# A change to a kernel

A Trainium2 kernel in raw Bass. Each change is traced through the code before it is run; then its result is given, and at the end why.

## The inputs

From the reference program:

~~~python
D_MODEL = 1024
BATCH = 1
SEQ = 1024
DEPTH = 1
DEC_BATCH = 8
DEC_SEQ = 16
PAST_LEN = 1024
CHUNK = 64
Q_BLOCK = 2 * CHUNK
N_HEADS = 16
HEAD_DIM = D_MODEL // N_HEADS
ATT_W = N_HEADS * HEAD_DIM
D_RNN = D_MODEL
RNN_BLOCKS = 16
RNN_BW = D_RNN // RNN_BLOCKS
CONV_W = 4
RG_C = 8.0
D_FF = ((8 * D_MODEL // 3 + 255) // 256) * 256
N_BRANCH = 2
N_MOD = 9
MACARON_W = 0.5
EPS = 1e-6
FGT_BIAS_INIT = 3.0
IN_COLS = 2 * D_RNN + 3 * ATT_W + N_HEADS + N_BRANCH * D_MODEL
IN_SPLITS = (D_RNN, 2 * D_RNN, 2 * D_RNN + ATT_W, 2 * D_RNN + 2 * ATT_W, 2 * D_RNN + 3 * ATT_W, 2 * D_RNN + 3 * ATT_W + N_HEADS, 2 * D_RNN + 3 * ATT_W + N_HEADS + D_MODEL)
kernel_name = 'hybrid_rglru_fox_macaron_stream_step'
~~~

The reference program's inputs, by name, type and shape:

~~~text
x_prompt: float32 [1, 1024, 1024]
x_sample: float32 [8, 16, 1024]
cache_k: float32 [1, 8, 1024, 16, 64]
cache_v: float32 [1, 8, 1024, 16, 64]
cache_logf: float32 [1, 8, 1024, 16]
state_conv: float32 [1, 8, 3, 1024]
state_rglru: float32 [1, 8, 1024]
c_prompt: float32 [1, 1024]
c_sample: float32 [8, 1024]
w_ada: float32 [1, 1024, 9216]
b_ada: float32 [1, 9216]
ffn1_norm: float32 [1, 1024]
ffn1_w1: float32 [1, 1024, 2816]
ffn1_w3: float32 [1, 1024, 2816]
ffn1_w2: float32 [1, 2816, 1024]
mix_norm: float32 [1, 1024]
w_in: float32 [1, 1024, 7184]
b_fgt: float32 [1, 16]
conv_w: float32 [1, 4, 1024]
conv_b: float32 [1, 1024]
rg_wa: float32 [1, 16, 64, 64]
rg_ba: float32 [1, 1024]
rg_wx: float32 [1, 16, 64, 64]
rg_bx: float32 [1, 1024]
rg_lam: float32 [1, 1024]
w_br_rnn: float32 [1, 1024, 1024]
w_br_att: float32 [1, 1024, 1024]
w_out: float32 [1, 1024, 1024]
ffn2_norm: float32 [1, 1024]
ffn2_w1: float32 [1, 1024, 2816]
ffn2_w3: float32 [1, 1024, 2816]
ffn2_w2: float32 [1, 2816, 1024]
final_norm: float32 [1024]
w_ada_f: float32 [1024, 2048]
b_ada_f: float32 [2048]
~~~

## The kernel

This version passes the check below. Parts that the changes do not touch are left out, as marked.

~~~python
import numpy as np
from contextlib import ExitStack
import concourse.bass as bass
from concourse import mybir
F32 = mybir.dt.float32
F32R = mybir.dt.float32r
ALU = mybir.AluOpType
ACT = mybir.ActivationFunctionType
AX = mybir.AxisListType
D = 1024
TP, SB, ST = 1024, 8, 16
TS = SB * ST
T = TP + TS
PAST = 1024
H, HD = 16, 64
KT = D // 128
CH = 384
# ... lines 18 to 21 left out
NMOD = 11
NSEQ = 1 + SB
# ... lines 24 to 26 left out
CREDIT = 4
ds = bass.ds
def tokens_of(chunk):
    return slice(chunk * CH, (chunk + 1) * CH)
def build(nc, a, o):
    with ExitStack() as ctx:
        program(nc, ctx, a, o)
def program(nc, ctx, a, o):
    def sb(stack, name, shape, dt=F32):
        return stack.enter_context(nc.sbuf_tensor(name, shape, dt))
    S = {}
    def sem(name):
        if name not in S:
            S[name] = ctx.enter_context(nc.semaphore(name))
# ... lines 41 to 46 stand in the diff
    w_hi = [sb(ctx, f"w_hi{n}", [128, 2048], F32R) for n in range(2)]
    w_lo = [sb(ctx, f"w_lo{n}", [128, 2048], F32R) for n in range(2)]
    mods = sb(ctx, "mods", [128, NMOD, KT, NSEQ])
# ... lines 50 to 56 stand in the diff
    states = sb(ctx, "states", [128, KT, 36])
    sp4 = sb(ctx, "sp4", [128, KT])
    lam_t = [sb(ctx, f"lam_t{n}", [128, KT]) for n in range(4)]
    past_last = sb(ctx, "past_last", [128, 1])
    tiny_col = sb(ctx, "tiny_col", [128, 1])
    wait_mark = sb(ctx, "wait_mark", [1, 2])
    b_fgt_col = sb(ctx, "b_fgt_col", [H, 1])
    wfl_hi = sb(ctx, "wfl_hi", [128, KT, H], F32R)
    wfl_lo = sb(ctx, "wfl_lo", [128, KT, H], F32R)
    new_logf = sb(ctx, "new_logf", [128, ST])
    new_f = sb(ctx, "new_f", [128, ST])
    ident_r = sb(ctx, "ident_r", [128, 128], F32R)
    causal_r = sb(ctx, "causal_r", [128, 128], F32R)
    pick_r = sb(ctx, "pick_r", [ST, 128], F32R)
    G_FFN1, G_MIX, G_FFN2, G_FINAL, G_CONVW, G_CONVB, G_BA, G_BX, G_LAM = (
        88, 96, 104, 112, 120, 152, 160, 168, 176)
    set2 = ExitStack()
    w_hi.append(sb(set2, "w_hi2", [128, 2048], F32R))
    w_lo.append(sb(set2, "w_lo2", [128, 2048], F32R))
    xs = ExitStack()
    x = sb(xs, "x", [128, KT, T])
    setup = ExitStack()
# ... lines 79 to 86 stand in the diff
    past_rows = sb(setup, "past_rows", [128, PAST // 128, SB * H])
    setup.close()
    normf = ExitStack()
    xn = [sb(normf, f"xn{n}", [128, KT, CH]) for n in range(2)]
    inv = sb(normf, "inv", [128, CH])
    normf.close()
    ffnf = ExitStack()
# ... lines 94 to 106 left out
    st = [sb(projf, f"st{n}", [128, T]) for n in range(2)]
# ... lines 108 to 152 left out
    satf.close()
    zf = ExitStack()
    zt = [sb(zf, f"z{n}", [128, T]) for n in range(3)]
    gb_t = [sb(zf, "gb_t0", [128, CH])]
    zpad = sb(zf, "zpad", [128, 4096 - 3 * T - CH])
    x2 = sb(zf, "x_again", [128, KT, T])
# ... lines 159 to 180 stand in the diff
    OUT_RAWS = (BRA_RAWS[0] + 2, BRA_RAWS[1] + 2)
    FFN2_RAWS = (OUT_RAWS[0] + 2, OUT_RAWS[1] + 2)
    def load_block(eng, block, slot, source):
        raw, ago, _, _ = slot
        eng.wait_ge(sem("w_lo_done"), block - ago + 1 + CREDIT)
        eng.dma_start(w_raw[raw][:].rearrange("p (k n) -> p k n", n=source.shape[-1]), source).then_inc(
            sem(f"w_raw_loaded{raw}"), 16)
    def split_hi(eng, block, slot, loads_before):
        raw, _, st, ago = slot
        eng.wait_ge(sem(f"w_raw_loaded{raw}"), 16 * (loads_before + 1))
        eng.wait_ge(sem("w_used"), block - ago + 1 + CREDIT)
        eng.activation(w_hi[st][:], w_raw[raw][:], ACT.Copy).then_inc(sem("w_hi_done"), 1)
    def split_lo(eng, block, slot):
        raw, _, st, _ = slot
        eng.wait_ge(sem("w_hi_done"), block + 1)
        eng.tensor_tensor(w_lo[st][:], w_raw[raw][:], w_hi[st][:].bitcast(F32), ALU.subtract).then_inc(
            sem("w_lo_done"), 1)
    def wait_block(eng, block):
        eng.wait_ge(sem("w_lo_done"), block + 1 + CREDIT)
    def mm3(eng, out, whi, wlo, ahi, alo, first, last, opens=None):
# ... lines 201 to 203 left out
        eng.matmul(out, whi, alo, start=False, stop=False)
        return eng.matmul(out, wlo, ahi, start=False, stop=last)
    def wcols(st, tile):
        h = w_hi[st][:].rearrange("p (k n) -> p k n", n=256)
        l = w_lo[st][:].rearrange("p (k n) -> p k n", n=256)
# ... lines 209 to 214 stand in the diff
        return nc.dram_tensor(name, shape, F32, kind="Internal").ap()
    x_dram = scratch("x_spill", [128, KT * T])
    q_dram, k_dram, a_dram, ga_dram, gb_dram, z1_dram = (
        scratch(name, [D, T]) for name in ("q_t", "k_t", "a_t", "gate_a_t", "gate_b_t", "z1_t"))
    bias_dram = scratch("prompt_bias", [H, TP])
    past_dram = scratch("sample_bias", [SB * H, PAST + ST])
    COL_XR, COL_GR, COL_Q, COL_K, COL_V, COL_FL = (D * n for n in range(6))
    COL_GA, COL_GB = COL_FL + H, COL_FL + H + D
    def minus_sums(eng, out, logf, initial):
        return eng.tensor_tensor_scan(out, ones[0:out.shape[0], 0:1].to_broadcast(list(out.shape)), logf, initial,
# ... lines 225 to 229 left out
    def log1p_vector(eng, tiles, name, e_ready):
# ... lines 231 to 233 left out
        eng.tensor_scalar(u, e, 1.0, None, ALU.add).then_inc(dve, 1)
        eng.wait_ge(dve, 1)
        eng.tensor_scalar(d, u, -1.0, None, ALU.add).then_inc(dve, 1)
# ... lines 237 to 239 left out
        eng.tensor_tensor(d, d, flag, ALU.add).then_inc(dve, 1)
# ... lines 241 to 243 left out
        eng.tensor_tensor(u, u, flag, ALU.add).then_inc(dve, 1)
# ... lines 245 to 249 left out
    def setup_sync(eng):
        for n in range(2):
            rows = (["b_ada", "b_ada_f"], ["ffn1_norm", "mix_norm", "ffn2_norm", "final_norm", "conv_w",
                                           "conv_b", "rg_ba", "rg_bx", "rg_lam"])[n]
            at = 0
            for name in rows:
# ... lines 256 to 258 left out
                     3: lambda v: v.rearrange("l w (r c) -> (l w r) c", c=128)}[len(v.shape)](v)
                eng.dma_start(vec_rows[n][at:at + v.shape[0], :], v).then_inc(sem("vec_loaded"), 16)
                at += v.shape[0]
# ... lines 262 to 273 stand in the diff
            eng.dma_start(state_rows[1 + n][:], conv_src[96 * n:96 * n + 96, :]).then_inc(sem("state_loaded"), 16)
        eng.dma_start(wfl_raw[:], kview(a["w_in"][0])[:, :, COL_FL:COL_FL + H]).then_inc(sem("fl_loaded"), 16)
# ... lines 276 to 290 stand in the diff
        eng.sem_inc(sem("ri_moved"), 2)
        for n in range(2):
            eng.sem_inc(sem(f"tok_stored{n}"), 16)
            eng.sem_inc(sem(f"st_stored{n}"), 16)
            eng.sem_inc(sem(f"a_stored{n}"), 16)
# ... lines 296 to 302 stand in the diff
        eng.wait_ge(sem("const"), CONSTS + 2)
        eng.activation(causal_r[:], mask_f[:], ACT.Copy).then_inc(sem("const_split"), 1)
        eng.wait_ge(sem("const"), CONSTS + 4)
        eng.activation(pick_r[:], mask_f[0:ST, :], ACT.Copy).then_inc(sem("const_split"), 1)
        eng.wait_ge(sem("fl_loaded"), 32)
        eng.activation(wfl_hi[:], wfl_raw[:], ACT.Copy).then_inc(sem("const_split"), 1)
        eng.wait_ge(sem("params_ready"), 1)
        eng.activation(lam_t[0][:], params[:, G_LAM:G_LAM + KT], ACT.Abs).then_inc(sem("lam_act"), 1)
# ... lines 311 to 333 stand in the diff
                          pattern=[[-1, 128]], channel_multiplier=1).then_inc(sem("const"), 1)
        eng.wait_ge(sem("const_split"), 2)
        eng.memset(mask_f[0:ST, :], 0.0).then_inc(sem("const"), 1)
        eng.wait_ge(sem("const"), CONSTS + 3)
# ... lines 338 to 350 stand in the diff
        eng.transpose(ps[6][:, 88:184], vec_rows[1][:], ident[0:96, 0:96]).then_inc(sem("setup_turned"), 1)
        eng.wait_ge(sem("c_act"), 1)
        for k in range(KT):
            last = eng.transpose(ps[4][:, NSEQ * k:NSEQ * k + NSEQ], c_rows[:, 128 * k:128 * k + 128],
                                 ident[0:NSEQ, 0:NSEQ])
        last.then_inc(sem("setup_turned"), 1)
        def turn_x(slot, tile, loads):
            eng.wait_ge(sem(f"x_rows_loaded{slot}"), 16 * loads)
            for half in range(2):
                eng.wait_ge(sem("x_moved"), tile * 2 + half + 1)
                for k in range(4):
# ... lines 362 to 370 stand in the diff
        for n in range(2):
            last = eng.transpose(ps[7][:, 64 + 96 * n:160 + 96 * n], state_rows[1 + n][:], ident[0:96, 0:96])
        last.then_inc(sem("states_turned"), 1)
        eng.wait_ge(sem("past_loaded"), 16 * SB)
        for half in range(2):
            eng.wait_ge(sem("bank7_moved"), half + 1)
# ... lines 377 to 403 stand in the diff
        for name in ("u_free", "y_free"):
# ... lines 405 to 421 stand in the diff
        eng.tensor_copy(conv_state[:], ps[7][:, 64:256]).then_inc(sem("bank7_moved"), 1)
        past_f = past_rows[:].rearrange("p k n -> p (k n)")
        for half in range(2):
            eng.wait_ge(sem("states_turned"), half + 2)
            eng.wait_ge(sem("bank7_moved"), half + 1)
            minus_sums(eng, past_f[:, 512 * half:512 * half + 512], ps[7], past_f[:, 511:512] if half else 0.0).then_inc(sem("bank7_moved"), 1)
        eng.wait_ge(sem("bank7_moved"), 3)
# ... lines 429 to 431 left out
        eng.tensor_tensor(wfl_lo[:], wfl_raw[:], wfl_hi[:].bitcast(F32), ALU.subtract).then_inc(sem("fl_w_lo"), 1)
        log1p_vector(eng, [t[:] for t in lam_t], "lam", 2)
        eng.tensor_scalar(lam_t[1][:], params[:, G_LAM:G_LAM + KT], -1.0, 0.0, ALU.mult, ALU.max).then_inc(sem("lam_dve"), 1)
        eng.wait_ge(sem("lam_dve"), LOG1P_STEPS + 1)
# ... lines 436 to 451 stand in the diff
                                     ALU.add, ALU.mult).then_inc(sem("mod_final"), 1)
        for m, half in ((2, 0.5), (5, 1.0), (8, 0.5)):
            eng.tensor_scalar(mods[:, m], mods[:, m], 1.0, half, ALU.add, ALU.mult).then_inc(sem("mod_final"), 1)
    def seq_bc(mod, k0=0, k1=KT):
        return mods[:, mod, k0:k1, 1:NSEQ].unsqueeze(3).to_broadcast([128, k1 - k0, SB, ST])
# ... lines 457 to 459 left out
            eng.wait_ge(sem("sq_ready"), g + 1)
# ... lines 461 to 465 left out
    def norm_scalar(eng, n, x_ready):
        for c in range(NC):
# ... lines 468 to 472 left out
            eng.activation(xn[c % 2][:], x[:, :, tokens_of(c)], ACT.Square).then_inc(sem("sq_ready"), 1)
# ... lines 474 to 476 left out
    def norm_hi(eng, g, c):
# ... lines 478 to 480 left out
        eng.activation(inv[:], ps[6 + c % 2][:, 0:CH], ACT.Sqrt, scale=1.0 / D, bias=eps_col[:]).then_inc(sem("rms_ready"), 1)
        eng.wait_ge(sem("h_ready"), g + 1)
        eng.activation(acts_hi[:, :, tokens_of(c)], xn[c % 2][:], ACT.Copy).then_inc(sem("h_hi"), 1)
    def norm_vector(eng, n):
        mod = (0, 3, 6)[n]
        if n == 0:
            eng.wait_ge(sem("mod_final"), 7)
        for c in range(NC):
# ... lines 489 to 498 left out
            eng.tensor_tensor(acts_lo[:, :, tokens_of(c)], h[:], acts_hi[:, :, tokens_of(c)].bitcast(F32),
                              ALU.subtract).then_inc(sem("h_lo"), 1)
# ... lines 501 to 521 left out
    def ffn_tensor(eng, f):
        block0 = (B_FFN1, B_FFN2)[f]
        with eng.Fori(0, FF_PAIRS) as i:
            it = f * FF_PAIRS + i
            for c in range(NC):
                for t in range(2):
                    n = 2 * c + t
                    g = it * 6 + n
                    eng.wait_ge(sem("u_free"), g - 2 + 1 + CREDIT)
# ... lines 531 to 534 left out
                    for which, bank in ((0, 2 * (n % 2)), (1, 2 * (n % 2) + 1)):
                        whi, wlo = wcols(FFN_SLOTS[which][2], t)
                        for k in range(KT):
                            opens = sem("w_used") if (n, which, k) == (0, 0, 0) else None
                            last = mm3(eng, ps[bank][:, 0:CH], whi[k], wlo[k], acts_hi[:, k, tokens_of(c)],
                                       acts_lo[:, k, tokens_of(c)], k == 0, k == KT - 1, opens)
                        if (n, which) == (5, 0):
                            last.then_inc(sem("w_used"), 1)
# ... lines 543 to 546 left out
            for c in range(NC):
                eng.wait_ge(sem("u_lo_done"), it * 6 + 2 * c + 2)
                for d in range(KT):
                    eng.wait_ge(sem("y_free"), it * 24 + c * 8 + d - 4 + 1 + CREDIT)
                    for t in range(2):
                        opens = sem("w_used") if (c, d, t) == (0, 0, 0) else None
# ... lines 553 to 556 left out
    def ffn_scalar(eng, f):
        block0, raws = ((B_FFN1, FFN1_RAWS), (B_FFN2, FFN2_RAWS))[f]
        eng.wait_ge(sem("h_lo"), NC * (0, 2)[f] + NC)
        with eng.Fori(0, FF_PAIRS) as i:
# ... lines 561 to 564 left out
            for n in range(6):
# ... lines 566 to 568 left out
                eng.wait_ge(sem("u_free"), g - 2 + 1 + CREDIT)
                eng.activation(gated[n % 2][:], ps[2 * (n % 2)][:, 0:CH], ACT.Silu).then_inc(sem("gated_ready"), 1)
                eng.wait_ge(sem("u_free"), g + 1 + CREDIT)
                eng.activation(u_hi[:, t, tokens_of(c)], u_f[n % 2][:], ACT.Copy).then_inc(sem("u_hi_done"), 1)
    def ffn_gpsimd(eng, f):
        block0 = (B_FFN1, B_FFN2)[f]
        with eng.Fori(0, FF_PAIRS) as i:
# ... lines 576 to 578 left out
            for n in range(6):
                c, t = n // 2, n % 2
                eng.wait_ge(sem("u_hi_done"), it * 6 + n + 1)
                eng.tensor_tensor(u_lo[:, t, tokens_of(c)], u_f[n % 2][:], u_hi[:, t, tokens_of(c)].bitcast(F32),
                                  ALU.subtract).then_inc(sem("u_lo_done"), 1)
# ... lines 584 to 606 left out
        last = eng.scalar_tensor_tensor(xt[:, d, t0:t0 + cp], bank[:, 0:cp], mods[:, gate, d, 0:1],
                                        xt[:, d, t0:t0 + cp], ALU.mult, ALU.add)
# ... lines 609 to 616 left out
            eng.wait_ge(sem("sq_ready"), g + 1)
# ... lines 618 to 638 left out
            eng.activation(xf[:], x[:, :, tokens_of(c)], ACT.Square).then_inc(sem("sq_ready"), 1)
# ... lines 640 to 743 left out
                                   sem("w_used") if (n, k) == (0, 0) else None)
# ... lines 745 to 768 left out
    def proj_scalar(eng):
# ... lines 770 to 781 left out
        def body(i, first):
            for j in range(7):
                for n in range(6):
# ... lines 785 to 790 left out
                    bank = ps[n][:, 0:CH]
# ... lines 792 to 804 left out
                    else:
# ... lines 806 to 810 left out
                        if c == NC - 1 and j != V:
                            eng.wait_ge(sem("proj_free"), g + 1 + 6)
                            dst = {Q: q_dram, K: k_dram, GA: ga_dram, GB: gb_dram}[j]
                            eng.dma_start(dst[ds(tile * 128, 128), :], st[t][:]).then_inc(sem(f"st_stored{t}"), 16)
# ... lines 815 to 823 left out
                    if (j, n) == (GA, 0):
                        for u in range(2):
                            eng.wait_ge(sem("rnn_done"), i * 2 + u + 1 + 2)
                            eng.dma_start(a_dram[ds(i * 256 + u * 128, 128), :], gl[u][:]).then_inc(sem(f"a_stored{u}"), 16)
# ... lines 828 to 830 left out
    def move_tokens(eng, i, j, n):
# ... lines 832 to 834 left out
        slot = n % 2
        eng.wait_ge(sem("tok_turned"), e + 1)
        eng.wait_ge(sem(f"tok_stored{slot}"), ((i * 2 + which) * 4 + TOK_BEFORE[n] + 1) * 16)
        eng.activation(tok[slot][:], ps[6 + slot][:, 0:CH].rearrange("p (m d) -> p m d", m=3), ACT.Copy).then_inc(sem("tok_moved"), 1)
# ... lines 839 to 843 left out
        eng.dma_start(prompt[:, 3 * c:3 * c + m1, cols], tok[slot][:, 0:m1, :]).then_inc(sem(f"tok_stored{slot}"), 16)
        if c == NC - 1:
            sample = o[name + "_sample"][0].rearrange("s t h d -> (s t) (h d)")
            eng.dma_start(sample[:, cols], tok[slot][:, 2, :]).then_inc(sem(f"tok_stored{slot}"), 16)
# ... lines 848 to 861 left out
    def forget_out(eng):
        eng.wait_ge(sem("bias_ready"), 1)
        eng.dma_start(bias_dram, rt[0][0:H, 0:TP]).then_inc(sem("bias_stored"), 16)
        eng.wait_ge(sem("lft_ready"), 1)
        eng.dma_start(o["logf_prompt"][0, 0].rearrange("(m p) h -> p m h", p=128), lft[:, 0:TP // 128, :]).then_inc(sem("logf_stored"), 16)
        eng.dma_start(o["logf_sample"][0].rearrange("s t h -> (s t) h"), lft[:, TP // 128, :]).then_inc(sem("logf_stored"), 16)
# ... lines 868 to 872 left out
    class Steps:
        def __init__(self, eng, name, base):
            self.eng, self.sem, self.base, self.n = eng, sem(name), base, 0
# ... lines 876 to 878 left out
        def settle(self):
            self.eng.wait_ge(self.sem, self.base + self.n)
    RNN_STEPS = 2 * 21
    def proj_vector(eng):
        eng.sem_inc(sem("rnn_done"), 2)
# ... lines 884 to 889 left out
        eng.tensor_tensor(it[1][0:H, :], it[1][0:H, :], rt[0][0:H, :], ALU.subtract).then_inc(sem("fl_done"), 1)
        eng.wait_ge(sem("fl_done"), 1)
        minus_sums(eng, rt[0][0:H, 0:TP], it[1][0:H, 0:TP], 0.0).then_inc(sem("bias_ready"), 1)
        def body(i, first):
# ... lines 894 to 920 left out
            for t in range(2):
# ... lines 922 to 944 left out
                eng.tensor_copy(states[:, ds(tile, 1), 28:36], xc[t][:, TP + ST - 1:T:ST].unsqueeze(1)).then_inc(sem("states_ready"), 1)
# ... lines 946 to 949 left out
        with eng.Fori(1, N_IT) as i:
            body(i, False)
    G_BRR = 42 * N_IT
    def brr_sync(eng):
# ... lines 954 to 956 left out
        w = kview(a["w_br_rnn"][0])
        def gate_in(j, t):
            if j == 0:
# ... lines 960 to 966 stand in the diff
        load_block(eng, B_BRR, BRR_SLOTS[0], w[:, :, 0:256])
        gate_in(0, 0)
        gate_in(0, 1)
        load_block(eng, B_BRR + 1, BRR_SLOTS[1], w[:, :, 256:512])
        for j in range(4):
            if j < 2:
                load_block(eng, B_BRR + j + 2, BRR_SLOTS[j + 2], w[:, :, 256 * j + 512:256 * j + 768])
# ... lines 974 to 981 left out
        eng.dma_start(past_dram[:, PAST:PAST + ST], new_f[:]).then_inc(sem("past_stored"), 16)
# ... lines 983 to 987 left out
    def brr_tensor(eng):
        for j in range(4):
            for n in range(6):
# ... lines 991 to 1001 left out
                for k in range(KT):
                    last = mm3(eng, ps[n][:, 0:CH], whi[k], wlo[k], acts_hi[:, k, tokens_of(c)],
                               acts_lo[:, k, tokens_of(c)], k == 0, k == KT - 1,
                               sem("w_used") if (n, k) == (0, 0) else None)
# ... lines 1006 to 1013 left out
            if j == 2:
                eng.wait_ge(sem("lf16_loaded"), 16)
                eng.wait_ge(sem("state_out_ready"), 2)
                eng.transpose(ps[6][:, 0:ST], lf16[:], ident[0:ST, 0:ST]).then_inc(sem("lf16_turned"), 1)
    def brr_scalar(eng):
        eng.wait_ge(sem("a_loaded"), 16)
        eng.wait_ge(sem("proj_full"), G_BRR)
        for c in range(NC):
            eng.activation(acts_hi[:, :, tokens_of(c)], a_stage[:, :, tokens_of(c)], ACT.Copy).then_inc(sem("a_hi"), 1)
# ... lines 1023 to 1026 left out
        for half in range(2):
            eng.activation(state_out[:, 512 * half:512 * half + 512], ps[6 + half][0:36, :], ACT.Copy).then_inc(sem("state_out_ready"), 1)
    def brr_gpsimd(eng):
        for j in range(1, 4):
            split_lo(eng, B_BRR + j, BRR_SLOTS[j])
    def brr_vector(eng):
        for c in range(NC):
            eng.wait_ge(sem("a_hi"), c + 1)
            eng.tensor_tensor(acts_lo[:, :, tokens_of(c)], a_stage[:, :, tokens_of(c)],
                              acts_hi[:, :, tokens_of(c)].bitcast(F32), ALU.subtract).then_inc(sem("a_lo"), 1)
        for j in range(4):
            for n in range(6):
# ... lines 1039 to 1045 stand in the diff
                eng.tensor_copy(new_logf[:], ps[6][:, 0:ST]).then_inc(sem("lf16_moved"), 1)
                eng.wait_ge(sem("lf16_moved"), 1)
                minus_sums(eng, new_f[:], new_logf[:], past_last[:]).then_inc(sem("new_f_ready"), 1)
    PAIRS = H // 2
    STEPS = 16
    def att_sync(eng):
# ... lines 1052 to 1055 left out
        eng.wait_ge(sem("past_stored"), 32)
        v_rows = o["v_prompt"][0, 0].rearrange("(m p) h d -> p m (h d)", p=128)
        with eng.Fori(0, PAIRS) as i:
            for hh in range(2):
                hd = i * 2 + hh
                eng.wait_ge(sem("pa_split"), hd + 1)
                for half in range(2):
                    rows = slice(64 * half, 64 * half + 64)
                    eng.dma_start(kf[rows, :], k_dram[ds(i * 128 + hh * 64, 64), 0:TP]).then_inc(sem("kq_loaded"), 16)
                    eng.dma_start(qf[rows, :], q_dram[ds(i * 128 + hh * 64, 64), 0:TP]).then_inc(sem("kq_loaded"), 16)
                eng.wait_ge(sem("pa_max"), i * 16 + 8 * hh + 8)
                eng.dma_start(kbias[hh][:], bias_dram[ds(hd, 1), :].to_broadcast([128, TP])).then_inc(sem(f"kbias_loaded{hh}"), 16)
                eng.wait_ge(sem("pa_pv"), i * 16 + 8 * hh + 8)
                eng.dma_start(vh[hh][:], v_rows[:, :, ds(hd * 64, 64)]).then_inc(sem(f"vh_loaded{hh}"), 16)
    def att_tensor(eng):
        eng.sem_inc(sem("pa_s"), 16)
        eng.sem_inc(sem("pa_pv"), 16)
# ... lines 1073 to 1138 left out
    def att_scalar(eng):
        eng.sem_inc(sem("pa_c4"), 1)
# ... lines 1141 to 1162 left out
    def att_gpsimd(eng):
        eng.sem_inc(sem("pa_split"), 1)
        def body(i, hh):
            hd = i * 2 + hh
            eng.wait_ge(sem("pa_hi"), hd + 1)
            eng.tensor_tensor(k_lo[hh][:], kf[:], k_hi[hh][:].bitcast(F32), ALU.subtract).then_inc(sem("pa_k_lo"), 1)
            eng.wait_ge(sem("pa_k_lo"), hd + 1)
            low = slice(64, 128)
            eng.tensor_tensor(q_hl[hh][low, :], qf[low, :], q_hl[hh][low, :].bitcast(F32), ALU.subtract).then_inc(sem("pa_split"), 1)
# ... lines 1172 to 1174 left out
    def att_vector(eng):
        eng.sem_inc(sem("pa_max"), 16)
        eng.sem_inc(sem("pa_c5"), 1)
        eng.sem_inc(sem("pa_out"), 2)
        eng.sem_inc(sem("pa_turned_in"), 1)
        with eng.Fori(0, PAIRS) as i:
            def maxima(k):
# ... lines 1182 to 1188 left out
                eng.tensor_tensor_reduce(pr[k % 4][:, 0:keys], psum[:, 1024 * (k % 2):1024 * (k % 2) + keys],
                                         kbias[hh][:, 0:keys], 1.0, -3e38, ALU.add, ALU.max, st_[:, 0:1]).then_inc(sem("pa_max"), 1)
# ... lines 1191 to 1215 left out
            for bk in range(2):
                cols = slice(512 * bk, 512 * bk + 512)
                hi = acts_hi[:, ds(i, 1), cols].rearrange("p o t -> p (o t)")
                lo = acts_lo[:, ds(i, 1), cols].rearrange("p o t -> p (o t)")
# ... lines 1220 to 1255 left out
    def sat_tensor(eng):
# ... lines 1257 to 1259 left out
        def scores(b, g):
            u = b * 2 + g
            base = 1536 * g
# ... lines 1263 to 1286 left out
        def finish(b, g):
            u = b * 2 + g
            base = 1536 * g
# ... lines 1290 to 1313 left out
    def sat_scalar(eng):
        eng.sem_inc(sem("sa_kev6"), 1)
        def stage(vb, vg, ub, ug):
# ... lines 1317 to 1327 left out
            if ub is not None:
                u = ub * 2 + ug
                base = 1536 * ug
# ... lines 1331 to 1334 left out
                eng.activation(spT[0:ST, NEWK, :], psum[0:ST, base + 1024:base + 1152], ACT.Copy).then_inc(sem("sa_pe2"), 1)
# ... lines 1336 to 1341 left out
    def sat_vector(eng):
        eng.sem_inc(sem("sa_kev7"), 1)
        eng.sem_inc(sem("sa_out"), 2)
# ... lines 1345 to 1347 left out
        def stage(vb, vg, ub, ug):
            for p in range(4):
# ... lines 1350 to 1358 left out
                if p == 0:
                    eng.wait_ge(sem("sa_sc"), u * 4 + 4 + 5)
                    eng.memset(wait_mark[:, 1:2], 0.0)
                    eng.tensor_tensor_reduce(sp[ug][:], psum[:, 1536 * ug:1536 * ug + PAST + ST], sp[ug][:], 1.0, -3e38,
                                             ALU.add, ALU.max, s_[:, 0:1]).then_inc(sem("sa_max"), 1)
# ... lines 1364 to 1370 left out
            if ub is not None:
                u = ub * 2 + ug
                base = 1536 * ug
                eng.wait_ge(sem("sa_pt1"), u + 1)
                eng.wait_ge(sem("sa_pv"), u + 2)
                eng.tensor_copy(spT[:, 4:8, :], psum[:, base + 512:base + 1024].rearrange("p (k n) -> p k n", k=4)).then_inc(sem("sa_pe1"), 1)
# ... lines 1377 to 1398 left out
    def merge_loads_ahead(eng):
        for j in range(2):
            load_block(eng, B_BRA + j, PAIR_SLOTS[j], pair_block("w_br_att")(j))
    def merge_sync(eng):
        eng.wait_ge(sem("sa_out"), UNITS + 2)
        def gate(q):
# ... lines 1405 to 1411 stand in the diff
            eng.dma_start(zt[d][:], z1_dram[128 * d:128 * d + 128, :]).then_inc(sem("z1_loaded"), 16)
        load_block(eng, B_BRA + 2, PAIR_SLOTS[0], pair_block("w_br_att")(2))
        eng.dma_start(x[:].rearrange("p k t -> p (k t)"), x_dram).then_inc(sem("x_again"), 16)
        for q in range(2, 24):
            gate(q)
            if q == 6:
                load_block(eng, B_BRA + 3, PAIR_SLOTS[1], pair_block("w_br_att")(3))
            if q in (12, 18):
                j = q // 6 - 2
                load_block(eng, B_OUT + j, PAIR_SLOTS[j], pair_block("w_out")(j))
        for j in (2, 3):
            load_block(eng, B_OUT + j, PAIR_SLOTS[j % 2], pair_block("w_out")(j))
    def merge_tensor(eng):
        for block0, base, done in ((B_BRA, 0, "m_free"), (B_OUT, 24, "o_free")):
            for j in range(4):
                for n in range(6):
# ... lines 1428 to 1440 left out
                    for k in range(KT):
                        last = mm3(eng, ps[n][:, 0:CH], whi[k], wlo[k], acts_hi[:, k, tokens_of(c)],
                                   acts_lo[:, k, tokens_of(c)], k == 0, k == KT - 1,
                                   sem("w_used") if (n, k) == (0, 0) else None)
# ... lines 1445 to 1448 left out
    def merge_scalar(eng):
# ... lines 1450 to 1454 left out
        for c in range(NC):
            for d in range(KT):
                eng.activation(acts_hi[:, d, tokens_of(c)], zt[d][:, tokens_of(c)], ACT.Copy).then_inc(sem("z_hi"), 1)
        for j in range(1, 4):
            pair_split(eng, B_OUT, j)
    def merge_gpsimd(eng):
        for j in range(1, 4):
            split_lo(eng, B_BRA + j, PAIR_SLOTS[j % 2])
        for j in range(4):
            split_lo(eng, B_OUT + j, PAIR_SLOTS[j % 2])
    def merge_vector(eng):
        for q in range(24):
# ... lines 1467 to 1473 stand in the diff
            eng.wait_ge(sem("m_step"), q + 1)
            z_ = zt[tile][:, tokens_of(c)]
            eng.tensor_tensor(z_, z_, gb_t[q % 2][:], ALU.add).then_inc(sem("m_free"), 1)
        for c in range(NC):
            for d in range(KT):
                eng.wait_ge(sem("z_hi"), 8 * c + d + 1)
                eng.tensor_tensor(acts_lo[:, d, tokens_of(c)], zt[d][:, tokens_of(c)],
                                  acts_hi[:, d, tokens_of(c)].bitcast(F32), ALU.subtract).then_inc(sem("z_lo"), 1)
        eng.wait_ge(sem("x_again"), 16)
        for q in range(24):
            d, c, n = q // 3, q % 3, q % 6
            eng.wait_ge(sem("m_full"), 24 + q + 1)
            add_gated(eng, ps[n], x, d, c, 5, "o_free", FF_PAIRS * KT + d)
    def x_set_up(eng):
        eng.wait_ge(sem("x_moved"), 2 * (T // 128) + CREDIT)
        eng.wait_ge(sem("mod_final"), 7)
    def x_after_ffn1(eng):
        eng.wait_ge(sem("y_free"), FF_PAIRS * 24 + CREDIT)
    def x_after_mixer(eng):
        eng.wait_ge(sem("o_free"), 24)
    block = ctx.enter_context(nc.Block())
    @block.sync
# ... lines 1496 to 1581 left out
~~~

## The check

Each version is built for the chip and then run in the instruction-level simulator with its race detector on. The run must end, and the outputs must be finite and agree with the reference within bounds. A version can fail by a data race, a semaphore race, a deadlock, NaN or inf, wrong values, a read of memory that it has not written, or a refusal by the build. The simulator fills memory that was never written with NaN and refuses most reads of bytes that still belong to an earlier tile. The race detector takes semaphore waits and drains, with what follows from them, as order. Queue order serves between TensorE's matmuls and transposes, except in the row-tile case below; on another engine it does not order a compute instruction's write after an earlier compute instruction's read, whatever the distance. It also counts as data races, when nothing orders them, two engines on one PSUM bank and 32-partition quadrant, reads included; two matmuls from different row tiles of one tiling mode into one bank and quadrant; and two Pool instructions in which different Q7 cores both read or both write the same 16 partitions, the cores being counted from each operand's start partition. A wait on an engine's compute instruction covers its earlier compute instructions. Most reads of SBUF or PSUM bytes last written under another tensor's name are refused, padding included.

## Change 1, to the kernel above

~~~diff
--- before.py
+++ after.py
@@ -41,6 +41,9 @@
         return S[name]
     psum = ctx.enter_context(nc.psum_tensor("psum", [128, 8 * 512], F32))
     ps = [psum[:, 512 * n:512 * n + 512] for n in range(8)]
+    adaf = ExitStack()
+    ada_w = [sb(adaf, f"ada_w{n}", [128, KT, 512]) for n in range(4)]
+    adaf.close()
     acts_hi = sb(ctx, "acts_hi", [128, KT, T], F32R)
     acts_lo = sb(ctx, "acts_lo", [128, KT, T], F32R)
     w_raw = [sb(ctx, f"w_raw{n}", [128, 2048]) for n in range(2)]
@@ -50,7 +53,6 @@
     params = sb(ctx, "params", [128, 88 + 96])
     ident = sb(ctx, "ident", [128, 128])
     ones = sb(ctx, "ones", [128, 128])
-    sum_rows = sb(ctx, "sum_rows", [2 * NSEQ, NSEQ])
     eps_col = sb(ctx, "eps_col", [128, 1])
     conv_state = sb(ctx, "conv_state", [128, SB * 3 * KT])
     h0 = sb(ctx, "h0", [128, SB * KT])
@@ -79,8 +81,8 @@
     x_rows = [sb(setup, f"x_rows{n}", [128, D]) for n in range(2)]
     vec_rows = [sb(setup, "vec_rows0", [88, 128]), sb(setup, "vec_rows1", [96, 128])]
     c_rows = sb(setup, "c_rows", [NSEQ, D])
-    cT = sb(setup, "cT", [128, KT, 2 * NSEQ], F32R)
-    mod_rows = [sb(setup, f"mod_rows{n}", [2 * NSEQ, 256]) for n in range(2)]
+    cT = sb(setup, "cT", [128, KT, NSEQ])
+    mod_rows = [sb(setup, f"mod_rows{n}", [NSEQ, 512]) for n in range(2)]
     state_rows = [sb(setup, "h0_rows", [SB * KT, 128])] + [sb(setup, f"conv_rows{n}", [96, 128]) for n in range(2)]
     wfl_raw = sb(setup, "wfl_raw", [128, KT, H])
     mask_f = sb(setup, "mask_f", [128, 128])
@@ -159,22 +161,20 @@
     zt += [sb(zf, f"z{n}", [128, T]) for n in range(3, KT)]
     gb_t.append(sb(zf, "gb_t1", [128, CH]))
     zf.close()
+    CONSTS = 4
     NORMS_BEFORE = 3
-    N_ADA = 4 * NMOD
-    B_FFN1 = N_ADA
+    B_FFN1 = 0
     B_PROJ = B_FFN1 + 3 * FF_PAIRS
     N_PROJ = 28
     B_BRR = B_PROJ + N_PROJ
     B_BRA = B_BRR + 4
     B_OUT = B_BRA + 4
     B_FFN2 = B_OUT + 4
-    ADA_SLOTS = [(0, 2, 0, 2), (1, 2, 1, 2)]
     FFN_SLOTS = [(0, 1, 2, 3), (1, 2, 0, 3), (0, 2, 1, 3)]
     PROJ_SLOTS = [(0, 1, 2, 3), (1, 2, 0, 2), (0, 2, 1, 3), (1, 2, 2, 3), (0, 2, 0, 3), (1, 2, 1, 3), (0, 2, 0, 2)]
     BRR_SLOTS = [(0, 1, 2, 3), (1, 2, 1, 3), (0, 2, 0, 3), (1, 2, 1, 2)]
     PAIR_SLOTS = [(0, 2, 0, 2), (1, 2, 1, 2)]
-    ADA_RAWS = (0, 0)
-    FFN1_RAWS = (N_ADA // 2, N_ADA // 2)
+    FFN1_RAWS = (0, 0)
     PROJ_RAWS = (FFN1_RAWS[0] + 2 * FF_PAIRS, FFN1_RAWS[1] + FF_PAIRS)
     BRR_RAWS = (PROJ_RAWS[0] + 16, PROJ_RAWS[1] + 12)
     BRA_RAWS = (BRR_RAWS[0] + 2, BRR_RAWS[1] + 2)
@@ -209,6 +209,7 @@
         return [h[:, k, 128 * tile:128 * tile + 128] for k in range(KT)], [l[:, k, 128 * tile:128 * tile + 128] for k in range(KT)]
     def kview(w):
         return w.rearrange("(k p) n -> p k n", p=128)
+    ADA_HALVES = 2 * NMOD
     w_ada_v = kview(a["w_ada"][0])
     w_adaf_v = kview(a["w_ada_f"])
     def scratch(name, shape):
@@ -262,12 +263,18 @@
         eng.dma_start(c_rows[0:1, :], a["c_prompt"]).then_inc(sem("c_loaded"), 16)
         eng.dma_start(c_rows[1:NSEQ, :], a["c_sample"]).then_inc(sem("c_loaded"), 16)
         xp = a["x_prompt"][0].rearrange("(m p) d -> m p d", p=128)
-        with eng.Fori(0, TP // 256) as i:
-            for k in range(2):
-                eng.wait_ge(sem("x_turned"), i * 4 + 2 * k - 2 + CREDIT)
-                eng.dma_start(x_rows[k][:], xp[i * 2 + k]).then_inc(sem(f"x_rows_loaded{k}"), 16)
-        eng.wait_ge(sem("x_turned"), 14 + CREDIT)
-        eng.dma_start(x_rows[0][:], a["x_sample"].rearrange("s t d -> (s t) d")).then_inc(sem("x_rows_loaded0"), 16)
+        def load_ada(h, slot, source):
+            eng.wait_ge(sem("ada_full"), h + 1)
+            eng.dma_start(ada_w[slot][:], source).then_inc(sem(f"ada_loaded{slot}"), 16)
+        def load_x(slot, tile, source):
+            eng.wait_ge(sem("x_turned"), tile * 2 - 2 + CREDIT)
+            eng.dma_start(x_rows[slot][:], source).then_inc(sem(f"x_rows_loaded{slot}"), 16)
+        with eng.Fori(0, 4) as i:
+            for k in range(4):
+                load_ada(i * 4 + k, k, w_ada_v[:, :, ds((i * 4 + k) * 512, 512)])
+                if k % 2 == 1:
+                    load_x(k // 2, i * 2 + k // 2, xp[i * 2 + k // 2])
+        load_x(0, TP // 128, a["x_sample"].rearrange("s t d -> (s t) d"))
         eng.dma_start(state_rows[0][:], a["state_rglru"].rearrange("l s (r c) -> (l s r) c", c=128)).then_inc(sem("state_loaded"), 16)
         conv_src = a["state_conv"].rearrange("l s j (r c) -> (l s j r) c", c=128)
         for n in range(2):
@@ -276,15 +283,11 @@
         eng.dma_start(b_fgt_col[:], a["b_fgt"].rearrange("l h -> h l")).then_inc(sem("fl_loaded"), 16)
         for b in range(SB):
             eng.dma_start(past_rows[:, :, H * b:H * b + H], a["cache_logf"][0, b].rearrange("(k p) h -> p k h", p=128)).then_inc(sem("past_loaded"), 16)
+        for h in range(16, ADA_HALVES):
+            view, at = (w_ada_v, h) if h < 18 else (w_adaf_v, h - 18)
+            load_ada(h, h % 4, view[:, :, 512 * at:512 * at + 512])
         eng.wait_ge(sem("bank7_moved"), 3)
         eng.dma_start(past_dram[:, 0:PAST], past_rows[:].rearrange("p k n -> p (k n)")).then_inc(sem("past_stored"), 16)
-        def ada(mod0, n, view):
-            with eng.Fori(0, n) as i:
-                for q in range(4):
-                    load_block(eng, (i + mod0) * 4 + q, ADA_SLOTS[q % 2],
-                               view[:, :, ds(i * D + q * 256, 256)])
-        ada(0, 9, w_ada_v)
-        ada(9, 2, w_adaf_v)
     def setup_scalar(eng):
         eng.sem_inc(sem("proj_free"), 6)
         eng.sem_inc(sem("tok_moved"), 2)
@@ -296,7 +299,7 @@
         eng.wait_ge(sem("c_loaded"), 32)
         eng.activation(c_rows[:], c_rows[:], ACT.Silu).then_inc(sem("c_act"), 1)
         eng.wait_ge(sem("setup_turned"), 2)
-        eng.activation(cT[:, :, 0:NSEQ], ps[4][:, 0:KT * NSEQ].rearrange("p (k s) -> p k s", k=KT),
+        eng.activation(cT[:], ps[4][:, 0:KT * NSEQ].rearrange("p (k s) -> p k s", k=KT),
                        ACT.Copy).then_inc(sem("c_act"), 1)
         eng.wait_ge(sem("const"), CONSTS)
         eng.activation(ident_r[:], ident[:], ACT.Copy).then_inc(sem("const_split"), 1)
@@ -311,23 +314,14 @@
         eng.wait_ge(sem("lam_act"), 1)
         eng.activation(lam_t[0][:], lam_t[0][:], ACT.Exp, scale=-1.0).then_inc(sem("lam_act"), 1)
         log1p_scalar(eng, lam_t[1][:], "lam")
-        with eng.Fori(0, NMOD) as i:
-            for q in range(4):
-                split_hi(eng, i * 4 + q, ADA_SLOTS[q % 2], i * 2 + q // 2)
     def setup_gpsimd(eng):
         eng.sem_inc(sem("w_lo_done"), CREDIT)
         eng.memset(ident[:], 0.0).then_inc(sem("const"), 1)
         eng.memset(ones[:], 1.0).then_inc(sem("const"), 1)
-        eng.memset(sum_rows[:], 0.0).then_inc(sem("const"), 1)
         eng.memset(eps_col[:], EPS).then_inc(sem("const"), 1)
-        eng.wait_ge(sem("const"), 4)
+        eng.wait_ge(sem("const"), 3)
         eng.affine_select(out=ident[:], in_=ident[:], compare_op=ALU.not_equal, fill=1.0, base=0,
                           pattern=[[-1, 128]], channel_multiplier=1).then_inc(sem("const"), 1)
-        eng.affine_select(out=sum_rows[:], in_=sum_rows[:], compare_op=ALU.not_equal, fill=1.0, base=0,
-                          pattern=[[-1, NSEQ]], channel_multiplier=1).then_inc(sem("const"), 1)
-        eng.wait_ge(sem("const"), 6)
-        eng.affine_select(out=sum_rows[:], in_=sum_rows[:], compare_op=ALU.not_equal, fill=1.0, base=-NSEQ,
-                          pattern=[[-1, NSEQ]], channel_multiplier=1).then_inc(sem("const"), 1)
         eng.memset(mask_f[:], 0.0).then_inc(sem("const"), 1)
         eng.wait_ge(sem("const"), CONSTS + 1)
         eng.affine_select(out=mask_f[:], in_=mask_f[:], compare_op=ALU.is_ge, fill=MASKED, base=0,
@@ -338,13 +332,10 @@
         eng.affine_select(out=mask_f[0:ST, :].rearrange("p (h q) -> p h q", q=ST),
                           in_=mask_f[0:ST, :].rearrange("p (h q) -> p h q", q=ST), compare_op=ALU.not_equal,
                           fill=1.0, base=0, pattern=[[0, 8], [-1, ST]], channel_multiplier=1).then_inc(sem("const"), 1)
-        with eng.Fori(0, NMOD) as i:
-            for q in range(4):
-                split_lo(eng, i * 4 + q, ADA_SLOTS[q % 2])
-    CONSTS = 7
     def setup_tensor(eng):
         eng.sem_inc(sem("w_used"), CREDIT - 1)
         eng.sem_inc(sem("x_turned"), CREDIT)
+        eng.sem_inc(sem("ada_full"), CREDIT)
         eng.wait_ge(sem("const"), CONSTS)
         eng.wait_ge(sem("vec_loaded"), 16 * 11)
         eng.transpose(ps[6][:, 0:88], vec_rows[0][:], ident[0:88, 0:88])
@@ -362,9 +353,28 @@
                     last = eng.transpose(ps[2 * slot + half][:, 128 * k:128 * k + 128],
                                          x_rows[slot][:, 512 * half + 128 * k:512 * half + 128 * k + 128], ident[:])
                 last.then_inc(sem("x_turned"), 1)
-        with eng.Fori(0, TP // 256) as i:
-            for k in range(2):
-                turn_x(k, i * 2 + k, i + 1)
+        def ada(h, slot, loads):
+            eng.wait_ge(sem(f"ada_loaded{slot}"), 16 * loads)
+            for k in range(KT):
+                last = eng.matmul(ps[4 + slot % 2][0:NSEQ, :], cT[:, k, :], ada_w[slot][:, k, :],
+                                  start=(k == 0), stop=(k == KT - 1))
+            last.then_inc(sem("ada_full"), 1)
+        def turn_rows(h, slot):
+            eng.wait_ge(sem("mod_rows_ready"), h + 1)
+            eng.wait_ge(sem("mod_ready"), h + 1)
+            for t in range(4):
+                last = eng.matmul(ps[6][:, NSEQ * t:NSEQ * t + NSEQ], mod_rows[slot % 2][:, 128 * t:128 * t + 128],
+                                  ident[0:NSEQ, 0:NSEQ], start=True, stop=True)
+            last.then_inc(sem("mod_turned"), 1)
+        eng.wait_ge(sem("c_act"), 2)
+        ada(0, 0, 1)
+        with eng.Fori(0, 4) as i:
+            for k in range(4):
+                h = i * 4 + k
+                ada(h + 1, (k + 1) % 4, i + 1 + (k + 1) // 4)
+                turn_rows(h, k)
+                if k % 2 == 1:
+                    turn_x(k // 2, i * 2 + k // 2, i + 1)
         turn_x(0, TP // 128, TP // 256 + 1)
         eng.wait_ge(sem("state_loaded"), 48)
         eng.transpose(ps[7][:, 0:64], state_rows[0][:], ident[0:64, 0:64])
@@ -377,27 +387,10 @@
             for k in range(4):
                 last = eng.transpose(ps[7][:, 128 * k:128 * k + 128], past_rows[:, 4 * half + k, :], ident[:])
             last.then_inc(sem("states_turned"), 1)
-        eng.wait_ge(sem("cT_lo"), 1)
-        with eng.Fori(0, NMOD) as i:
-            for q in range(4):
-                bank, st = 4 + q % 2, q % 2
-                wait_block(eng, i * 4 + q)
-                hi = w_hi[st][:].rearrange("p (k n) -> p k n", n=256)
-                lo = w_lo[st][:].rearrange("p (k n) -> p k n", n=256)
-                for k in range(KT):
-                    mm = eng.matmul(ps[bank][0:2 * NSEQ, 0:256], cT[:, k, :], hi[:, k, :], start=(k == 0), stop=False)
-                    if k == 0:
-                        mm.then_inc(sem("w_used"), 1)
-                    last = eng.matmul(ps[bank][0:2 * NSEQ, 0:256], cT[:, k, :], lo[:, k, :], start=False, stop=(k == KT - 1))
-                last.then_inc(sem("ada_full"), 1)
-                eng.wait_ge(sem("mod_rows_ready"), i * 4 + q + 1)
-                if q == 0:
-                    eng.wait_ge(sem("mod_ready"), i + 1)
-                for t in range(2):
-                    col = (2 * q + t) * NSEQ
-                    last = eng.matmul(ps[6][:, col:col + NSEQ], mod_rows[q % 2][:, 128 * t:128 * t + 128],
-                                      sum_rows[:], start=True, stop=True)
-                last.then_inc(sem("mod_turned"), 1)
+        for h in range(16, ADA_HALVES):
+            if h + 1 < ADA_HALVES:
+                ada(h + 1, (h + 1) % 4, (h + 1) // 4 + 1)
+            turn_rows(h, h % 4)
     def setup_vector(eng):
         eng.sem_inc(sem("x_moved"), CREDIT)
         eng.sem_inc(sem("mod_ready"), 1)
@@ -405,17 +398,28 @@
             eng.sem_inc(sem(name), CREDIT)
         eng.wait_ge(sem("setup_turned"), 1)
         eng.tensor_copy(params[:], ps[6][:, 0:184]).then_inc(sem("params_ready"), 1)
-        eng.wait_ge(sem("c_act"), 2)
-        eng.tensor_tensor(cT[:, :, NSEQ:2 * NSEQ], ps[4][:, 0:KT * NSEQ].rearrange("p (k s) -> p k s", k=KT),
-                          cT[:, :, 0:NSEQ].bitcast(F32), ALU.subtract).then_inc(sem("cT_lo"), 1)
         def move_x(slot, tile):
             for half in range(2):
                 eng.wait_ge(sem("x_turned"), tile * 2 + half + 1 + CREDIT)
                 eng.tensor_copy(x[:, 4 * half:4 * half + 4, ds(tile * 128, 128)],
                                 ps[2 * slot + half][:].rearrange("p (k n) -> p k n", k=4)).then_inc(sem("x_moved"), 1)
-        with eng.Fori(0, TP // 256) as i:
-            for k in range(2):
-                move_x(k, i * 2 + k)
+        def copy_rows(h, slot):
+            eng.wait_ge(sem("ada_full"), h + 1 + CREDIT)
+            eng.tensor_copy(mod_rows[slot % 2][:], ps[4 + slot % 2][0:NSEQ, :]).then_inc(sem("mod_rows_ready"), 1)
+        def add_bias(h, mod, half):
+            eng.wait_ge(sem("mod_turned"), h + 1)
+            eng.tensor_tensor(mods[:, mod, 4 * half:4 * half + 4, :],
+                              ps[6][:, 0:4 * NSEQ].rearrange("p (k s) -> p k s", k=4),
+                              params[:, ds(h * 4, 4)].unsqueeze(2).to_broadcast([128, 4, NSEQ]),
+                              ALU.add).then_inc(sem("mod_ready"), 1)
+        eng.wait_ge(sem("params_ready"), 1)
+        copy_rows(0, 0)
+        with eng.Fori(0, 4) as i:
+            for k in range(4):
+                copy_rows(i * 4 + k + 1, (k + 1) % 4)
+                add_bias(i * 4 + k, i * 2 + k // 2, k % 2)
+                if k % 2 == 1:
+                    move_x(k // 2, i * 2 + k // 2)
         move_x(0, TP // 128)
         eng.wait_ge(sem("states_turned"), 1)
         eng.tensor_copy(h0[:], ps[7][:, 0:64])
@@ -436,16 +440,11 @@
         eng.tensor_tensor(lam_t[0][:], lam_t[0][:], lam_t[1][:], ALU.add).then_inc(sem("lam_dve"), 1)
         eng.wait_ge(sem("lam_dve"), LOG1P_STEPS + 2)
         eng.tensor_scalar(sp4[:], lam_t[0][:], 4.0, None, ALU.mult).then_inc(sem("lam_dve"), 1)
-        eng.wait_ge(sem("params_ready"), 1)
-        with eng.Fori(0, NMOD) as i:
-            for q in range(4):
-                eng.wait_ge(sem("ada_full"), i * 4 + q + 1)
-                eng.tensor_copy(mod_rows[q % 2][:], ps[4 + q % 2][0:2 * NSEQ, 0:256]).then_inc(sem("mod_rows_ready"), 1)
-            eng.wait_ge(sem("mod_turned"), i * 4 + 4)
-            eng.tensor_tensor(mods[:, i, :, :], ps[6][:, 0:KT * NSEQ].rearrange("p (k s) -> p k s", k=KT),
-                              params[:, ds(i * KT, KT)].unsqueeze(2).to_broadcast([128, KT, NSEQ]),
-                              ALU.add).then_inc(sem("mod_ready"), 1)
-        eng.wait_ge(sem("mod_ready"), NMOD + 1)
+        for h in range(16, ADA_HALVES):
+            if h + 1 < ADA_HALVES:
+                copy_rows(h + 1, (h + 1) % 4)
+            add_bias(h, h // 2, h % 2)
+        eng.wait_ge(sem("mod_ready"), ADA_HALVES + 1)
         for m, g in ((1, G_FFN1), (4, G_MIX), (7, G_FFN2), (10, G_FINAL)):
             eng.scalar_tensor_tensor(mods[:, m], mods[:, m], 1.0,
                                      params[:, g:g + KT].unsqueeze(2).to_broadcast([128, KT, NSEQ]),
@@ -960,7 +959,7 @@
                 eng.wait_ge(sem(f"st_stored{t}"), (4 * N_IT + 1) * 16)
             else:
                 eng.wait_ge(sem(f"z1_stored{t}"), 16 * j)
-            eng.dma_start(st[t][:], ga_dram[256 * j + 128 * t:256 * j + 128 * t + 128, :]).then_inc(sem(f"ga_loaded{t}"), 16)
+            eng.dma_start(st[t][:], ga_dram[256 * j + 128 * t:256 * j + 128 * t + 128, :]).then_inc(sem(f"gate_loaded{t}"), 16)
         def out(j, t):
             eng.wait_ge(sem("br_free"), 6 * j + 3 * t + 3)
             eng.dma_start(z1_dram[256 * j + 128 * t:256 * j + 128 * t + 128, :], st[t][:]).then_inc(sem(f"z1_stored{t}"), 16)
@@ -1039,7 +1038,7 @@
                 t, c = n // 3, n % 3
                 eng.wait_ge(sem("br_full"), 6 * j + n + 1)
                 if c == 0:
-                    eng.wait_ge(sem(f"ga_loaded{t}"), 16 * (j + 1))
+                    eng.wait_ge(sem(f"gate_loaded{t}"), 16 * (j + 1))
                 eng.tensor_tensor(st[t][:, tokens_of(c)], ps[n][:, 0:CH], st[t][:, tokens_of(c)], ALU.mult).then_inc(sem("br_free"), 1)
             if j == 3:
                 eng.wait_ge(sem("lf16_turned"), 1)
@@ -1405,7 +1404,7 @@
             tile, c = q // 3, q % 3
             if q >= 2:
                 eng.wait_ge(sem("m_free"), q - 1)
-            eng.dma_start(gb_t[q % 2][:], gb_dram[128 * tile:128 * tile + 128, tokens_of(c)]).then_inc(sem(f"gb_loaded{q % 2}"), 16)
+            eng.dma_start(gb_t[q % 2][:], gb_dram[128 * tile:128 * tile + 128, tokens_of(c)]).then_inc(sem(f"gate_loaded{q % 2}"), 16)
         gate(0)
         gate(1)
         for d in range(KT):
@@ -1467,7 +1466,7 @@
             j, n = q // 6, q % 6
             tile, c = q // 3, q % 3
             eng.wait_ge(sem("m_full"), q + 1)
-            eng.wait_ge(sem(f"gb_loaded{q % 2}"), 16 * (q // 2 + 1))
+            eng.wait_ge(sem(f"gate_loaded{q % 2}"), 16 * (q // 2 + 1 + 4))
             if q == 0:
                 eng.wait_ge(sem("z1_loaded"), 16 * KT)
             eng.tensor_tensor(gb_t[q % 2][:], ps[n][:, 0:CH], gb_t[q % 2][:], ALU.mult).then_inc(sem("m_step"), 1)
~~~

### Trace

1. The diff, in order.
 - `ada_w0..3`: [128,8,512] F32, opened and closed before `acts_hi`, so it aliases.
 - `sum_rows` goes. `cT` becomes F32 [128,8,9]; `mod_rows` becomes [9,512].
 - `CONSTS = 4`; `B_FFN1 = 0`; `FFN1_RAWS = (0, 0)`; the ADA slots go. `ADA_HALVES` = 22.
 - setup_sync: `load_ada` (`ada_full`, `ada_loaded{slot}`) is interleaved with `load_x`; the past store moves after the last ada loads.
 - setup_scalar: `cT` is copied whole; the ADA `split_hi` loop goes.
 - setup_gpsimd: the `sum_rows` work and the `split_lo` loop go.
 - setup_tensor: `ada` (banks 4, 5), `turn_rows` (bank 6), `turn_x` (banks 0-3), then a static tail for h = 16..21.
 - setup_vector: `cT_lo` goes; `copy_rows`, `add_bias` and `move_x` interleave; same tail.
 - `ga_loaded{t}` and `gb_loaded{n}` merge into `gate_loaded{n}`, the gb waits gaining 4.

2. Does `ada_w` touch anything live? Four tiles of 8*512*4 = 16384 bytes make 65536. `acts_hi` and `acts_lo` take 36864 each, 73728 together, so `w_raw` lies beyond. The first writer of those bytes under the new name is `norm_hi`, which waits `h_ready`. Vector produces that after `mod_ready` >= 23, hence after `mod_turned` 22 and every `ada` matmul. The last ada DMAs were waited on by TensorE. Ordered, and `acts_*` is written under its own name before it is read.

3. Load slots. `load_ada(h)` waits `ada_full` >= h+1, with 4 credits. h=0 needs 1 (credit); h=4 needs 5, which is `ada(0)` done; h=20 needs 21, which is `ada(16)` done. The slot is free each time. TensorE waits 16*loads: `ada(0,0,1)`; at i=0,k=3 `ada(4,0,2)`; at i=3,k=3 `ada(16,0,5)`. Slot 0 receives h=0,4,8,12,16, so the fifth load is h=16. In the tail, h=20 gives 20//4+1 = 6, correct.

4. Can sync and TensorE block each other? `ada(16)` precedes `turn_x` of tile 7 on TensorE. On sync, load 16 follows `load_x(0, 8)`, which needs `x_turned` >= 18. Tile 6 brings it to 4+14 = 18, at i=3,k=1, earlier than `ada(16)`. `load_x(1,7)` needs 16, from tile 5. The state, forget and past loads have no wait. Load 21 needs `ada(17)`, which follows the state and past transposes; their data are already issued. `bank7_moved` 3 comes from Vector before its tail. No cycle.

5. The TensorE/Vector handshake. Vector: `copy_rows(0)`, then `copy_rows(h+1)`, `add_bias(h)`. TensorE: `ada(0)`, then `ada(h+1)`, `turn_rows(h)`. At h=0, `turn_rows` needs `mod_rows_ready` 1 and `mod_ready` 1 (the initial increment). `copy_rows(1)` needs `ada_full` 6 = 4+2. `add_bias(0)` needs `mod_turned` 1. At h=7 it is `ada(8)`, `mod_ready` 8 from `add_bias(6)`. At h=21 both sides omit the next half. Every wait is satisfiable.

6. Does `ada(h+1)` overwrite a bank still being read? It writes bank 4+(h+1)%2, last read by `copy_rows(h-1)`. `turn_rows(h-1)` waited `mod_rows_ready` >= h just before. Bank 4 at h=0 held the c transposes; `wait_ge(sem("c_act"), 2)` closes it. Bank 6: the parameter copy precedes `copy_rows(0)` on Vector, and later trips wait `mod_ready`. `mod_rows` slot (h+1)%2 was read by `turn_rows(h-1)`, and `add_bias(h-1)` waited for that before `copy_rows(h+1)`. All closed by semaphores, not queue order.

7. Operands. fp32 stationary [128,9] and moving [128,512] give a [9,512] fp32 output, exactly one 2 KiB bank; the Trainium skill's PSUM page allows 512 columns. One accumulation group is open per bank, opened by k=0. The four `turn_rows` matmuls share bank 6 with start set each time, but none accumulates, so cleared bits lose nothing. K=9 sits in one row tile.

8. Indices. `mod` = 2i + k//2 = h//2, `half` = h%2; `params` column 4h equals 8*mod + 4*half. `w_ada` has 18 halves, the final matrix 4, from `h - 18`. Values agree, and `mod_ready` ends at 1+22.

9. Constants. Three memsets, `wait const 3`, one select: 4 = `CONSTS`; the mask steps give 5, 6, 7, 8, matching `CONSTS + 1..4`.

10. Weight counters without ADA. Block 0: load needs `w_lo_done` 4 (credit), split needs `w_used` 2 against 3 given. Block 1 needs 3. Block 2 needs `w_used` 4, given as block 0 opens, and `w_lo_done` 5 for its raw slot. Load counts start at 0 on both raws. Consistent.

11. Removed waits. The scalar splits once covered scalar's reads of `mask_f` and `wfl_raw` before `xn` overlays setup. Vector's log1p still waits on `lam_act`, a later scalar instruction, and `mod_final` follows. Covered.

12. The past store. `past_rows` now spans bytes 20256..24352 of setup, formerly 18496..22592; `xn` spans 0..24576, overlapping both ways. Is the store ordered before `xn[1]` is written? `x_set_up` does not wait `past_stored`; norm_scalar's opening lines are left out. The Trainium skill's DMA page says a queue orders no completions, so the former position before the ada loads gave no order either. The order that served before must be a wait on `past_stored`, which the move leaves intact. This remains the least visible place.

13. Gate semaphores. Each slot gets four ga increments, 64, all waited by brr_vector at j=3. Gb loads start after `sa_out`, so the first wait, 80, can be met only by the first gb load. q=23 needs 16*16 = 256 = 64 + 12*16. No mixed increments.

14. Space. Setup grows to 24352 bytes, still under the norm frame's 26112; the peak does not rise. Semaphores net one more (four added, cT_lo and two gate names gone); the total cannot be formed.

15. Forecast: no certain fault found. The riskiest new access is `norm_hi` writing `acts_hi` over `ada_w`, closed by `eng.wait_ge(sem("mod_ready"), ADA_HALVES + 1)` ahead of `h_ready`. The remaining doubt is a data race on `past_rows`. The version should pass.

Verdict before the run: it passes the check (chance of passing: 74 in 100).

### Result

The version failed with a data race.

~~~text
RaceCondition: Single-core race (core 0)
WRITE(xn1) without proper synchronization with prior op READ(past_rows) that updates past_stored to 16, but this WRITE only waited on past_stored >= 0. The prior op is SDMA packets on HWDGE queue of SP (qSPDynamicHW) engines 0,1,2,3,4,5,6,7,8,9,10,11,12,13,14,15 (#57 on engine 0).
Prior Instruction I-158 :  SP DMACopy wait:S[bank7_moved]>=3 out=[dt.float32@sample_bias_set:[[1040, 128], [1, 1024]]] in=[dt.float32@past_rows_set:[[1024, 128], [1, 1024]]] queue=qSPDynamicHW mode=Copy oob_is_err=True cce_op=AluOpType.bypass single_packet=False ant_dge_precooked=True  update:S[past_stored]+=16
Current Instruction I-813 : ACT Activation out=[dt.float32@xn1_set:[[3072, 128], [1, 3072]]] in=[dt.float32@x_set+384:[[9216, 128], [1152, 8], [1, 384]], 0, 1, 0] func=ActivationFunctionType.Square  update:S[sq_ready]++1
~~~

## Trying a fix

The SP store behind `bank7_moved` >= 3 reads `past_rows`, and scalar's Square writes `xn1` over those bytes having waited only for `past_stored` >= 0. Formerly the store preceded the ada loads in the same queue. Within one ring a later packet's write follows an earlier packet's read, so waits that led from those loads to `mod_final` also covered the store's read. The change sets the store after load 21, so no awaited load follows it. Step 12 points at the place, but that position did give order, without a wait on `past_stored`. The repair must order the finished read before the norm. The store cannot go before load 16, since Vector reaches `bank7_moved` 3 only after `copy_rows(16)`. An explicit wait in `x_set_up`, likely called ahead of norm 0, keeps the new load order.

~~~diff
--- before.py
+++ after.py
@@ -1485,4 +1485,5 @@
             add_gated(eng, ps[n], x, d, c, 5, "o_free", FF_PAIRS * KT + d)
     def x_set_up(eng):
+        eng.wait_ge(sem("past_stored"), 16)
         eng.wait_ge(sem("x_moved"), 2 * (T // 128) + CREDIT)
         eng.wait_ge(sem("mod_final"), 7)
~~~

The store's full count of 16 means its read has ended, so scalar's later Square into `xn1` is ordered. The store waits only for `bank7_moved` 3, which needs nothing from the norm, so no cycle arises. The second increment of `past_stored` comes in brr_sync, likely ordered after this wait through the projections, and att_sync still waits for 32. The patch adds no memory or semaphore. The main risk is a later fault that this race hid. Chance of passing: 87 in 100.

The patched version passed the check.

The run confirms that a wait for 16 on `past_stored` in `x_set_up` suffices; the patched version was not run on a chip. The patch cures the fault and keeps the change. The wait is wider than the race: the norm likely starts only once the store has landed, `xn0` included, which `past_rows` does not touch. That norm 0 calls `x_set_up` was inferred, since the lines that would show it are left out. The words "no awaited load follows it" above hold only for waits ahead of norm 0: the weight loads of `brr_sync`, for example, come later and are awaited, but too late to cover this write. Moving the store between loads 16 and 17 would likely serve too; untested.

## Why change 1 failed

The order within a ring rests on the Trainium skill's DMA page: a later descriptor's completion implies that earlier ones have finished reading. It reaches the whole store because store and loads have 128 partitions each, so both use all 16 engines. Before the change, 44 ada blocks loaded after the store protected these lines. A chip is exposed too: nothing orders the engine write after the DMA read, so past sums could be overwritten before they are stored; not run.

The trace in hindsight. Step 12 reached the right buffer and the right move, then closed it wrongly. It said "a queue orders no completions, so the former position before the ada loads gave no order either", and inferred that the protection "must be a wait on `past_stored`, which the move leaves intact".

Missing completion order between DMAs does not mean that no order exists. A later packet's write in the same ring still follows an earlier packet's read, and a read is what had to be over here.

The printed `x_set_up` waits only on `x_moved` and `mod_final`, and after the move neither depends on the store. That was enough to doubt the supposed wait.

Step 15 inherited the error: it ranked `acts_hi` over `ada_w` as riskiest and left `past_rows` as a doubt. The byte counts in step 12 are right.

To carry over. When a change moves a DMA later on its queue, check which later DMAs' completion waits used to cover its read, counting the engines each uses, and whether the wait for a DMA still behind it on that queue comes before its source bytes are reused. If none does, a wait on the moved DMA's own full count gives the order.
